# A change to a kernel

A Trainium2 kernel in raw Bass. Each change is traced through the code before it is run; then its result is given, and at the end why.

## The inputs

From the reference program:

~~~python
D_MODEL = 1024
BATCH = 1
SEQ = 256
DEPTH = 2
DEC_BATCH = 1
DEC_SEQ = 512
PAST_LEN = 128
N_MIXERS = 2
D_FF = 2816
FFN_RESIDUAL_WEIGHT = 0.5
CONV_WIDTH = 31
CONV_HALF = CONV_WIDTH // 2
N_HEADS = 8
QK_NOPE_DIM = 128
QK_ROPE_DIM = 64
V_HEAD_DIM = 128
Q_LORA_RANK = 384
KV_LORA_RANK = 256
ROPE_THETA = 10000.0
Q_BLOCK = 128
NORM_EPS = 1e-6
kernel_name = 'hybrid_conformer_mla_encoder'
_drawn_inputs = setup_inputs
def setup_inputs(seed: int = 0) -> dict:
    key = jax.random.key(seed)
    ks = iter(jax.random.split(key, 64))
    def w(shape, fan_in):
        return jax.random.normal(next(ks), shape, jnp.float32) * fan_in ** -0.5
    def g(n):
        return 1.0 + 0.01 * jax.random.normal(next(ks), (n,), jnp.float32)
    def b(n):
        return 0.01 * jax.random.normal(next(ks), (n,), jnp.float32)
    p = {}
    p['x_prompt'] = jax.random.normal(next(ks), (BATCH, SEQ, D_MODEL), jnp.float32)
    p['x_sample'] = jax.random.normal(next(ks), (DEC_BATCH, DEC_SEQ, D_MODEL), jnp.float32)
    def add_ffn(prefix):
        p[prefix + '_pre_g'] = g(D_MODEL)
        p[prefix + '_w_gate'] = w((D_MODEL, D_FF), D_MODEL)
        p[prefix + '_w_up'] = w((D_MODEL, D_FF), D_MODEL)
        p[prefix + '_w_down'] = w((D_FF, D_MODEL), D_FF)
        p[prefix + '_post_g'] = g(D_MODEL)
    add_ffn('l0_ffn1')
    p['l0_mix_pre_g'] = g(D_MODEL)
    p['l0_conv_w_pw1'] = w((D_MODEL, 2 * D_MODEL), D_MODEL)
    p['l0_conv_b_pw1'] = b(2 * D_MODEL)
    p['l0_conv_w_dw'] = w((CONV_WIDTH, D_MODEL), CONV_WIDTH)
    p['l0_conv_b_dw'] = b(D_MODEL)
    p['l0_conv_ln_g'] = g(D_MODEL)
    p['l0_conv_ln_b'] = b(D_MODEL)
    p['l0_conv_w_pw2'] = w((D_MODEL, D_MODEL), D_MODEL)
    p['l0_conv_b_pw2'] = b(D_MODEL)
    p['l0_mix_post_g'] = g(D_MODEL)
    add_ffn('l0_ffn2')
    add_ffn('l1_ffn1')
    p['l1_mix_pre_g'] = g(D_MODEL)
    p['l1_mla_w_dq'] = w((D_MODEL, Q_LORA_RANK), D_MODEL)
    p['l1_mla_q_norm_g'] = g(Q_LORA_RANK)
    p['l1_mla_w_uq'] = w((Q_LORA_RANK, N_HEADS * (QK_NOPE_DIM + QK_ROPE_DIM)), Q_LORA_RANK)
    p['l1_mla_w_dkv'] = w((D_MODEL, KV_LORA_RANK + QK_ROPE_DIM), D_MODEL)
    p['l1_mla_kv_norm_g'] = g(KV_LORA_RANK)
    p['l1_mla_w_uk'] = w((KV_LORA_RANK, N_HEADS * QK_NOPE_DIM), KV_LORA_RANK)
    p['l1_mla_w_uv'] = w((KV_LORA_RANK, N_HEADS * V_HEAD_DIM), KV_LORA_RANK)
    p['l1_mla_w_o'] = w((N_HEADS * V_HEAD_DIM, D_MODEL), N_HEADS * V_HEAD_DIM)
    p['l1_mix_post_g'] = g(D_MODEL)
    add_ffn('l1_ffn2')
    return p
def setup_inputs(seed=0):
    import zlib
    import numpy as np
    out = dict(_drawn_inputs(seed))
    spreads = {}
    factors = {'l0_ffn1_pre_g': 7.749,
     'l0_ffn1_post_g': 8.0,
     'l0_mix_pre_g': 7.321,
     'l0_conv_b_pw1': 4.33,
     'l0_conv_ln_g': 5.233,
     'l0_conv_ln_b': 4.063,
     'l0_mix_post_g': 7.168,
     'l0_ffn2_pre_g': 8.0,
     'l0_ffn2_post_g': 8.0,
     'l1_ffn1_pre_g': 8.0,
     'l1_ffn1_post_g': 8.0,
     'l1_mix_pre_g': 8.0,
     'l1_mla_q_norm_g': 8.0,
     'l1_mla_kv_norm_g': 8.0,
     'l1_mix_post_g': 64.0,
     'l1_ffn2_pre_g': 64.0,
     'l1_ffn2_post_g': 64.0,
     'l0_conv_b_dw': 4.219,
     'l0_conv_b_pw2': 3.575}
    for name, (base, spread) in spreads.items():
        noise = np.random.default_rng([zlib.crc32(name.encode()), seed]).standard_normal(out[name].shape)
        drawn = base * np.exp(spread * noise) if base else spread * noise
        out[name] = __import__('jax').numpy.asarray(drawn.astype(out[name].dtype))
    for name, factor in factors.items():
        out[name] = (out[name] * factor).astype(out[name].dtype)
    return out
~~~

## The kernel

This version passes the check below. Parts that the changes do not touch are left out, as marked.

~~~python
from contextlib import ExitStack
import concourse.bass as bass
from concourse import mybir
F32 = mybir.dt.float32
F32R = mybir.dt.float32r
I32 = mybir.dt.int32
ALU = mybir.AluOpType
ACT = mybir.ActivationFunctionType
AX_X = mybir.AxisListType.X
P = 128
D_MODEL = 1024
KT = D_MODEL // P
D_FF = 2816
PROMPT, SAMPLE = 256, 512
TOK = PROMPT + SAMPLE
TILES = TOK // P
HALF = TOK // 2
WIDE = 512
EPS = 1e-6
SUBS = ("ffn", "conv", "ffn", "ffn", "mla", "ffn")
CHUNKS = D_FF // P
FFN_BLOCKS = ((0, 4), (4, 2), (6, 4), (10, 4), (14, 4), (18, 4))
PLAIN = 4
# ... lines 24 to 31 stand in the diff
POOLED = [sum(g - 1 for g in POOL_TAPS[:c]) for c in range(CHAINS + 1)]
PAD = TAPS // 2
SEG = PROMPT + 2 * PAD
PADDED = SEG + SAMPLE + 2 * PAD
CONV_OUT = PADDED - 2 * PAD
PART = CONV_OUT // 2
CIN_SLOTS = 4
PHASES = 4
GROUP = P // PHASES
STEPS = 9
SPREAD = STEPS * PHASES
FAR = (PROMPT + 4 * PHASES) // PHASES
# ... lines 44 to 51 stand in the diff
QT, KVT = Q_RANK // P, KV_RANK // P
LAT = QT + KVT + 1
KV_COLS = KV_RANK + ROPE
PAIRS = HEADS // 2
SCALE = float(NOPE + ROPE) ** -0.5
# ... lines 57 to 70 left out
UNIT0, SLOT, LOADED, UNIT, SUM_NO = [], [], [], {}, {}
def place_units():
    for b, kind in enumerate(SUBS):
# ... lines 74 to 111 left out
def row_unit(b, c, h=0):
    if SUBS[b] == "ffn":
        return UNIT["row", b, c // 2 * 2, h]
    return UNIT0[b] + (2 * KT if SUBS[b] == "conv" else 15) + c
# ... lines 116 to 120 left out
VECS = _col
# ... lines 122 to 125 left out
PAIR_OUT = ((2, 2, 0, 1), (4, 5, 1, 0), (5, 6, 0, 0), (6, 7, 1, 1))
# ... lines 127 to 138 left out
class Plan:
# ... lines 140 to 145 left out
        self.up_start, self.up_end, self.out_start, self.out_end = [], [], [], []
        self.freed = {}
        self.clock = 0.0
# ... lines 149 to 151 left out
    def split(self):
        return TASKS[self.task][1] if self.task < len(TASKS) else UNITS
    def add(self, us, *step):
        self.steps.append(step)
        self.clock += us
# ... lines 157 to 159 left out
    def weights(self, ahead=7.0, until=None):
# ... lines 161 to 176 left out
def plan():
    s = Plan()
    def up(b, c, half, middle=()):
        q = s.q[b, c, half]
        s.weights(until=column_unit(b, c) + 1)
# ... lines 182 to 190 left out
        for c, half in order:
            s.q[b, c, half] = len(s.q)
    def down(b, n, t, h, j):
        c0, nc = blocks(b)[n]
# ... lines 195 to 197 left out
        s.weights(until=row_unit(b, c0 + nc - 1, h))
# ... lines 199 to 260 left out
    def convolution(b):
        dve = pool = s.clock
        at_d, at_p, inputs = [0, 0], [0, 0], [0]
        added = {}
        def splits(**until):
# ... lines 266 to 278 stand in the diff
                    at_p[:] = c + 1, 0
        def dve_until(clock):
            nonlocal dve
            while dve < clock and at_d[0] < inputs[0]:
                c, j = at_d
                if j < DVE_TAPS[c]:
                    s.add(0, "chain", c, j)
                    dve += 1.1
                    at_d[1] += 1
                else:
                    pool_until(dve)
                    if c not in added:
                        pool_until(1e9 if dve + 1.9 > clock else pool + 1e-9)
                        if c not in added:
                            dve = min(pool, clock)
                            continue
                    dve = max(dve, added[c]) + 1.3
                    s.add(0, "convolved", c)
                    at_d[:] = c + 1, 0
            dve = max(dve, clock)
        def on_dve(us, *step):
            nonlocal dve
            s.add(0, *step)
            dve += us
        def item(c, half):
# ... lines 304 to 337 stand in the diff
            pool_until(dve + 4)
            dve_until(dve + 2)
    def opening(b, order):
        for i, (c, half) in enumerate(order):
# ... lines 342 to 359 left out
    for b, kind in enumerate(SUBS):
# ... lines 361 to 409 left out
        else:
# ... lines 411 to 480 left out
            s.weights(until=row_unit(b, 3))
            for t in range(TILES):
                for h in range(2):
                    down(b, 0, t, h, 2 * t + h)
            s.weights(until=row_unit(b, 7))
            last_down(b)
# ... lines 487 to 493 stand in the diff
        def sbuf(name, shape, dt=F32):
            size = 4
            for n in shape[1:]:
                size *= n
            spot[name] = place[0]
            place[0] += (size + 31) // 32 * 32
            return nc.alloc_sbuf_tensor_at(name, shape, dt, offset=spot[name])
        def over(name, shape, offset, dt=F32):
            return nc.alloc_sbuf_tensor_at(name, shape, dt, offset=offset)
        def sem(name):
            return ctx.enter_context(nc.semaphore(name))
        x = sbuf("x", [P, TILES, D_MODEL])
        xn = sbuf("xn", [P, 2, KT, TOK], F32R)
# ... lines 507 to 517 left out
        rope = sbuf("rope", [P, TILES, 2, ROPE])
# ... lines 519 to 522 left out
        spare = (place[0] + 31) // 32 * 32
        room = nc.sbuf_usable_end - spare
# ... lines 525 to 533 left out
        assert room >= block_bytes + 3 * HALF * 4, room
        y_gained = over("y_gained", [P, D_MODEL], spot["xn"])
        cin = over("cin", [P, CIN_SLOTS, D_MODEL], spot["y"])
        co = over("co", [P, KT, TOK], spot["hid"])
        pacc = over("pacc", [P, 2, CONV_OUT], spare)
# ... lines 539 to 545 stand in the diff
        zs = over("zs", [P, 2, KT, P], spare + 2 * D_MODEL * 4)
        lat_tok = over("lat_tok", [P, TILES, Q_RANK + KV_RANK], spare)
        lat = over("lat", [P, 2, LAT, TOK], spot["y"], F32R)
        lat_g = over("lat_g", [P, Q_RANK + KV_RANK], spot["hid"] + 4 * TOK * 4)
        qn = over("qn", [P, 2, 2, TOK], spot["hid"] + 4 * TOK * 4, F32R)
        keys = over("keys", [P, TILES + 2, P], spot["hid"] + 4 * TOK * 4 + 2 * TOK * 4)
        kn = over("kn", [P, 2, 2, TOK], spot["w_hi"] + 4 * D_MODEL * 4, F32R)
        val = over("val", [P, 2, 2, TILES, VDIM], spot["w_stage"] + 4 * D_MODEL * 4, F32R)
        qr7 = [over("qr7_hi", [P, TOK], spot["g_pre"], F32R), over("qr7_lo", [P, TOK], spot["junk"], F32R)]
        probs = over("probs", [P, 3, SAMPLE], spare)
        pt = [[over("pt0_hi", [P, KEYS, 2 * P], spot["w_hi"] + 7 * D_MODEL * 4, F32R),
# ... lines 557 to 563 stand in the diff
        vec_loaded, ident_loaded, rope_loaded = sem("vec_loaded"), sem("ident_loaded"), sem("rope_loaded")
        pre_loaded, post_loaded, lat_g_loaded = sem("pre_loaded"), sem("post_loaded"), sem("lat_g_loaded")
        w_loaded = [sem(f"w_loaded{s}") for s in range(RING)]
        w_rounded, w_split = sem("w_rounded"), sem("w_split")
        up_full, act_done, prod_done, h_hi, up_done = (
            sem(n) for n in ("up_full", "act_done", "prod_done", "h_hi", "up_done"))
        out_full, y_done, y_sq, y_gain, x_done, x_sq = (
            sem(n) for n in ("out_full", "y_done", "y_sq", "y_gain", "x_done", "x_sq"))
        xn_ready, turn_full, turn_hi, turn_done = (
            sem(n) for n in ("xn_ready", "turn_full", "turn_hi", "turn_done"))
        newton = sem("newton")
        pair_full, pair_first, pair_sum, gate_done, pair_prod, pair_hi, pair_done = (sem(n) for n in (
            "pair_full", "pair_first", "pair_sum", "gate_done", "pair_prod", "pair_hi", "pair_done"))
# ... lines 577 to 585 stand in the diff
            sem(n) for n in ("lat_full", "lat_sq", "rope_part", "lat_done"))
        lat_turn_full, lat_hi, lat_turned = sem("lat_turn_full"), sem("lat_hi"), sem("lat_turned")
        blanks = sem("blanks")
        rq_full, rq_done, rq_turn_full, qr_hi, qr_done = (
            sem(n) for n in ("rq_full", "rq_done", "rq_turn_full", "qr_hi", "qr_done"))
        proj_full, proj_hi, proj_done = sem("proj_full"), sem("proj_hi"), sem("proj_done")
        s_full, s_max, s_nmax, s_exp, s_inv, p_done = (
            sem(n) for n in ("s_full", "s_max", "s_nmax", "s_exp", "s_inv", "p_done"))
        pt_full, pt_hi, pt_done = sem("pt_full"), sem("pt_hi"), sem("pt_done")
        pv_full, o_hi, o_done, stored = sem("pv_full"), sem("o_hi"), sem("o_done"), sem("stored")
# ... lines 596 to 601 left out
        def v(name, k):
            return vec[:, VEC[name] + k:VEC[name] + k + 1]
# ... lines 604 to 612 left out
        def sum_parts(b, i, part):
# ... lines 614 to 616 left out
            one, op, two = {1: ("21", ALU.add, "22"), 2: (1, ALU.subtract, "11"), 3: ("11", ALU.subtract, "21"),
# ... lines 618 to 632 left out
        def wait_free(engine, u):
# ... lines 634 to 636 left out
            if what == "up":
                engine.wait_ge(up_full, n)
# ... lines 639 to 661 left out
        def tap_in(c, j):
            return cin[:, c % CIN_SLOTS, j:j + CONV_OUT]
        def halves(t):
            return t.rearrange("p (a n) -> p a n", a=2)
        def taps_sum():
            return ps[:, 4:6, 0:PART]
        def phases(c):
            return cin[:, c % CIN_SLOTS, 0:PHASES * IN_N].rearrange("p (j n) -> p j n", j=PHASES)
        def sums_out(c):
# ... lines 671 to 676 stand in the diff
        LN_BANKS = (0, 2, 6)
        block = ctx.enter_context(nc.Block())
        @block.sync
        def _(sp):
            def row(to, n, loaded):
                sp.dma_start(to, rows[n:n + 1, :].broadcast_to([P, D_MODEL])).then_inc(loaded, 16)
            def load(u):
# ... lines 684 to 709 stand in the diff
            load_x(1)
            load_x(2)
            load(0)
# ... lines 713 to 721 left out
            sp.dma_start(vec[:, :], vectors).then_inc(vec_loaded, 16)
            sp.dma_start(rope[:, :, :, :], rope_in).then_inc(rope_loaded, 16)
            load(6)
            load(7)
            for u in [i for i in range(RING, UNITS) if LOADED[i]]:
                for b, kind in enumerate(SUBS):
# ... lines 728 to 730 left out
                    if u == middle and b > 0:
                        sp.wait_ge(y_gain, TILES * b)
                        row(g_post[:, :], POST_ROW + b, post_loaded)
                    if u == middle and kind != "mla" and b + 1 < len(SUBS):
                        sp.wait_ge(xn_ready, TILES * (b + 1))
# ... lines 736 to 742 stand in the diff
                if u == UNIT0[4] + LATENT_W:
                    sp.wait_ge(out_full, work.out_end[3])
                    sp.dma_start(lat_g[:, 0:Q_RANK], rows[Q_ROW:Q_ROW + 1, 0:Q_RANK].broadcast_to([P, Q_RANK])
                                 ).then_inc(lat_g_loaded, 16)
                    sp.dma_start(lat_g[:, Q_RANK:], rows[KV_ROW:KV_ROW + 1, 0:KV_RANK].broadcast_to([P, KV_RANK])
                                 ).then_inc(lat_g_loaded, 16)
                wait_free(sp, u)
# ... lines 750 to 764 stand in the diff
                sp.wait_ge(x_done, norm_no(5, t) + 1)
                sp.dma_start(y_out[toks(t), :], x[:, t, :]).then_inc(stored, 16)
            for h in range(2):
                sp.wait_ge(x_done, norm_no(5, TILES - 1) + 1 + h)
                sp.dma_start(y_out[toks(TILES - 1), half_row(h)], x[:, TILES - 1, half_row(h)]).then_inc(stored, 16)
            sp.wait_ge(stored, 16 * (TILES + 1))
# ... lines 771 to 844 left out
        def _(pe):
# ... lines 846 to 889 left out
            def down(b, n, t, h, j, d):
                c0, nc_ = blocks(b)[n]
# ... lines 892 to 901 left out
                else:
                    pe.wait_ge(o_done, 3 * (c0 + nc_ - 1) + t // 2 + 1)
# ... lines 904 to 912 left out
                for k in range(nc_):
                    if SUBS[b] == "ffn" and t in (0, 3) and h == 0:
                        if n == 0:
                            pe.wait_ge(up_done, work.q[b, k, t // 3] + 1)
                        elif k % 2 == 0:
                            pe.wait_ge(pair_done, 4 * (work.pairs[b, c0 + k, 1] // 2) + (3 if t == 0 else 4))
# ... lines 919 to 924 left out
            def turn(b, t):
                no = norm_no(b, t)
                pe.wait_ge(xn_ready, no + 1)
                for i in range(2):
                    if t in (2, 4) and b > 0:
                        pe.wait_ge(y_done, work.out_end[b - 1] - (2 if t == 2 else 0))
# ... lines 931 to 935 left out
                        mm = pe.transpose(ps[:, turn_bank(t) + i, k * P:(k + 1) * P],
                                          y[:, t, (4 * i + k) * P:(4 * i + k + 1) * P], ident[:, :])
                    mm.then_inc(turn_full, 1)
# ... lines 939 to 953 stand in the diff
                if t == 0:
                    pe.wait_ge(up_done, work.q[1, KT - 1, 1] + 1)
                    pe.wait_ge(conv_done, CHAINS)
# ... lines 957 to 966 stand in the diff
                        out, src = out[0:NEAR, :], co[:, k, 2 * t * PHASE_TOK:2 * t * PHASE_TOK + NEAR]
                    else:
                        src = co[:, k, (t - 2) * PHASE_TOK + NEAR:(t - 1) * PHASE_TOK]
# ... lines 970 to 979 left out
            def latent(which, t, i):
                pe.wait_ge(turn_done, 2 * norm_no(4, t + 1))
                pe.wait_ge(w_split, UNIT0[4] + (3 if which == "q" else 7))
                if i < 4:
                    pe.wait_ge(y_done, work.out_end[3] - 5 + i)
# ... lines 985 to 991 left out
            def lat_turn(which, t):
                pe.wait_ge(lat_done, work.lat[which, t] + 1)
                if t == 0:
                    pe.wait_ge(turn_done, 2 * norm_no(4, 5))
                else:
                    last = {3: ("q", 5), 4: ("kv", 2), 5: ("kv", 3)}.get(t, (which, t - 1)) if which == "kv" else (which, t - 1)
                    pe.wait_ge(lat_turned, work.lat_turn[last] + 1)
                bank, c0 = lat_bank(which, t), 0 if which == "q" else Q_RANK
# ... lines 1000 to 1003 left out
            def rope_q(t):
                pe.wait_ge(lat_turned, work.lat_turn["q", t] + 1)
                pe.wait_ge(w_split, UNIT0[4] + 8)
# ... lines 1007 to 1119 left out
        def _(act):
            def split(u):
# ... lines 1122 to 1127 left out
            def up(b, c, half, part, q):
# ... lines 1129 to 1132 left out
                if SUBS[b] == "conv":
                    if q - work.up_start[b] >= 2:
                        act.wait_ge(up_done, q - 1)
                    act.activation(act_out[:, q % 2, 0:HALF], ps[:, bank + 1, 0:HALF], ACT.Sigmoid,
                                   bias=v("b_pw1", KT + c)).then_inc(act_done, 1)
                else:
                    act.activation(act_out[:, q % 2, 0:HALF], ps[:, bank, 0:HALF], ACT.Silu).then_inc(act_done, 1)
            def take(b, c, half, q):
                c0 = max(s for s, _ in FFN_BLOCKS if s <= c)
# ... lines 1142 to 1144 left out
            def winograd(b, c, g, i, m):
# ... lines 1146 to 1151 left out
                elif i in (2, 4, 5, 6):
                    o = (2, 4, 5, 6).index(i)
                    _, n, chunk, half = PAIR_OUT[o]
# ... lines 1155 to 1157 left out
                    else:
                        act.wait_ge(pair_prod, 4 * no + o + 1)
                        act.activation(hid[:, 0, hid_chunk(c) + chunk, cols(half)], ps[:, PAIR_BANKS[1][i % 3], 0:HALF],
                                       ACT.Copy).then_inc(pair_hi, 1)
            def block_sum(b, n):
                i, part = SUM_STEPS[n]
                if part == "s":
                    act.wait_ge(sum_step, 16 * FFNS.index(b) + n + 1)
                    act.activation(sums[i][:, 0], raw_sums[i][:, 1], ACT.Copy).then_inc(sum_hi, 1)
            def spill(b, t):
                act.wait_ge(xn_ready, norm_no(b, t) + 1)
                act.dma_start(x_kept[toks(t), :], x[:, t, :]).then_inc(spilled, 16)
            def reload(b):
                act.wait_ge(pair_full, 7 * work.pairs[b, CHUNKS - 2, 1] + 4)
                for t in range(TILES):
                    act.dma_start(x[:, t, :], (x_kept if b > 0 else x_in)[toks(t), :]).then_inc(x_loaded[t], 16)
            squares = [(x_loaded[0], 0)]
            def squared(ins, done, n):
                ins.then_inc(done, 1)
                squares[0] = (done, n)
            def square(b, t):
                for h in range(2):
                    act.wait_ge(y_done, work.out_end[b] - 2 * (TILES - t) + h + 1)
                    act.wait_ge(*squares[0])
                    squared(act.activation(junk[:, half_row(h)], y[:, t, half_row(h)], ACT.Square,
                                           scale=square_scale(D_MODEL, factor(b)), accum_out=stat[:, 0, t, h:h + 1]),
# ... lines 1184 to 1198 left out
            def turn(b, t):
                for i in range(2):
                    act.wait_ge(turn_full, 2 * norm_no(b, t) + i + 1)
# ... lines 1202 to 1220 stand in the diff
                    act.wait_ge(ln_back, 2 * t + i + 1)
                    if t >= 2:
                        act.wait_ge(ln_done, 2 * (t - 1))
                    for k in range(4 * i, 4 * i + 4):
                        ins = act.activation(zs[:, t % 2, k, :], ps[:, base + i, k % 4 * P:(k % 4 + 1) * P],
                                             ACT.Silu, bias=v("ln_b", k), scale=v("ln_g", k))
                    ins.then_inc(ln_act, 1)
# ... lines 1228 to 1236 left out
            def lat_turn(which, t):
                k0, bank = 0 if which == "q" else QT, lat_bank(which, t)
                act.wait_ge(lat_turn_full, work.lat_turn[which, t] + 1)
                act.activation(lat[:, 0, k0:k0 + 3, toks(t)], ps[:, bank, 0:3 * P].rearrange(
                    "p (a n) -> p a n", a=3), ACT.Copy).then_inc(lat_hi, 1)
            def rope_turn(t):
                act.wait_ge(rq_turn_full, t + 1)
                for e, (hi, _) in enumerate(rope_places(t)):
                    for to, (p0, n) in hi:
                        ins = act.activation(to, turned_pairs(t, e, p0, n), ACT.Copy)
                ins.then_inc(qr_hi, 1)
            def proj(h, i):
                no, bank = 6 * h + i, 2 + i % 2
                act.wait_ge(proj_full, no + 1)
                if i < 2:
                    to, src = qn[:, h % 2, 0, cols(i)], ps[:, bank, 0:HALF]
                elif i < 4:
                    to, src = kn[:, h % 2, 0, cols(i - 2)], ps[:, bank, 0:HALF]
                else:
                    t0, nt = (0, 4) if i == 4 else (4, 2)
                    to = val[:, h % 2, 0, t0:t0 + nt, :]
                    src = ps[:, bank, 0:nt * P].rearrange("p (a n) -> p a n", a=nt)
                act.activation(to, src, ACT.Copy).then_inc(proj_hi, 1)
            def score(n):
# ... lines 1261 to 1264 left out
                act.activation(probs[:, n % 3, 0:nk], ps[:, n % 2, 0:nk], ACT.Exp, bias=soft[:, 1, n % 3:n % 3 + 1],
                               scale=SCALE, accum_out=soft[:, 2, n % 3:n % 3 + 1]).then_inc(s_exp, 1)
# ... lines 1267 to 1327 left out
        def _(dve):
# ... lines 1329 to 1378 left out
            def take(b, c, half, q):
                c0 = max(s for s, _ in FFN_BLOCKS if s <= c)
# ... lines 1381 to 1386 left out
            def winograd(b, c, g, i, m):
# ... lines 1388 to 1399 left out
                def low(o):
                    if g:
                        _, _, chunk, half = PAIR_OUT[o]
# ... lines 1403 to 1436 left out
            def block_sum(b, n):
# ... lines 1438 to 1447 left out
                out, one, two, op = sum_parts(b, i, part)
# ... lines 1449 to 1476 left out
            def scale(b, t):
# ... lines 1478 to 1481 left out
                dve.wait_ge(x_loaded[t], 16 * (FFNS.index(b) + 2))
                for h in range(2):
                    dve.wait_ge(y_gain, norm_no(b, t) + 1 + h)
# ... lines 1485 to 1505 left out
            def turn(b, t):
                for i in range(2):
                    dve.wait_ge(turn_hi, 2 * norm_no(b, t) + i + 1)
                    dst = [xn[:, j, 4 * i:4 * i + 4, toks(t)] for j in range(2)]
                    dve.tensor_tensor(dst[1], ps[:, turn_bank(t) + i, :].rearrange("p (a n) -> p a n", a=4),
                                      dst[0].bitcast(F32), ALU.subtract).then_inc(turn_done, 1)
# ... lines 1512 to 1518 stand in the diff
                    for f, n in ((0, PAD), (PAD + PROMPT, 2 * PAD), (SEG + PAD + SAMPLE, PAD)):
                        dve.memset(cin[:, slot, f:f + n], 0.0).then_inc(pads, 1)
                near, far = (cin[:, slot, f:f + n].rearrange("p (n i) -> p i n", i=PHASES)
                             for f, n in ((PAD, PROMPT), (SEG + PAD, SAMPLE)))
                gated(c, q, ((near, 0, PHASES, NEAR), (far[:, 0:1, :], PROMPT, 1, P)) if half == 0
                      else ((far[:, 1:, :], 0, PHASES - 1, P),))
            def gated(c, q, parts):
                for to, f, i, n in parts:
                    a, gate = (t[:, f:f + i * n].rearrange("p (i n) -> p i n", i=i)
                               for t in (ps[:, 2 * (q % 2), :], act_out[:, q % 2, :]))
                    ins = dve.scalar_tensor_tensor(to, a, v("b_pw1", c), gate, ALU.add, ALU.mult)
# ... lines 1530 to 1587 stand in the diff
                dve.wait_ge(ln_full, t + 1)
                for i in range(2):
                    dve.bn_stats(bn[:, t, 6 * i:6 * i + 6], ps[:, base + i, :]).then_inc(ln_stat, 1)
# ... lines 1591 to 1601 left out
            def roped(ins):
                parts[0] += 1
                ins.then_inc(rope_part, 1)
            def lat_norm(which, t):
                q, i = which == "q", work.lat[which, t]
                n, which_stat, c0 = Q_RANK if q else KV_RANK, 0 if q else 1, 0 if q else Q_RANK
                two = slice(t, t + 2)
# ... lines 1609 to 1622 left out
                for j in range(2):
                    ins = dve.scalar_tensor_tensor(lat_tok[:, t + j, c0:c0 + n], src[:, j, 0:n], both_c[j][7],
                                                   lat_g[:, c0:c0 + n], ALU.mult, ALU.mult)
                    if not q:
# ... lines 1627 to 1630 left out
                        ins = dve.tensor_tensor(keys[:, t + j, :].rearrange("p (o n) -> p o n", o=2), a, b_, ALU.add)
# ... lines 1632 to 1652 left out
            def rope_turn(t):
                dve.wait_ge(qr_hi, t + 1)
                for e, places in enumerate(rope_places(t)):
                    for (hi, (p0, n)), (lo, _) in zip(*places):
                        ins = dve.tensor_tensor(lo, turned_pairs(t, e, p0, n), hi.bitcast(F32), ALU.subtract)
                ins.then_inc(qr_done, 1)
            def proj(h, i):
                no, bank = 6 * h + i, 2 + i % 2
                dve.wait_ge(proj_hi, no + 1)
                if i < 2:
                    to, src = [qn[:, h % 2, j, cols(i)] for j in range(2)], ps[:, bank, 0:HALF]
                elif i < 4:
                    to, src = [kn[:, h % 2, j, cols(i - 2)] for j in range(2)], ps[:, bank, 0:HALF]
                else:
                    t0, nt = (0, 4) if i == 4 else (4, 2)
                    to = [val[:, h % 2, j, t0:t0 + nt, :] for j in range(2)]
# ... lines 1669 to 1683 left out
            def probs_turn(n):
                nt, j = Q_KEYS[n % 6][1] // P, n // 2
                dve.wait_ge(pt_hi, n + 1)
                to = [pt[j % 2][i][:, 0:nt, n % 2 * P:(n % 2 + 1) * P] for i in range(2)]
                dve.tensor_tensor(to[1], ps[:, 4 + n % 2, 0:nt * P].rearrange("p (a n) -> p a n", a=nt),
                                  to[0].bitcast(F32), ALU.subtract).then_inc(pt_done, 1)
            def value(j):
                q0 = j % 3 * 2 * P
                dve.wait_ge(o_hi, j + 1)
                dve.tensor_tensor(xn[:, 1, j // 3, q0:q0 + 2 * P], ps[:, 6 + j % 2, 0:2 * P],
                                  xn[:, 0, j // 3, q0:q0 + 2 * P].bitcast(F32), ALU.subtract).then_inc(o_done, 1)
            waited = [False, False]
            for kind, *at in work.steps:
# ... lines 1697 to 1722 left out
                elif kind == "glu":
                    glu(*at)
                elif kind == "chain":
# ... lines 1726 to 1733 stand in the diff
                    stats(*at)
                elif kind == "lat_norm":
                    lat_norm(*at)
# ... lines 1737 to 1756 left out
def kernel(**inputs):
# ... lines 1758 to 1776 left out
    for kind, pre in WEIGHT_SETS:
# ... lines 1778 to 1815 left out
    vectors = np.zeros((P, VECS), np.float32)
    def column(name, t):
        t = t.reshape(-1, P).T
        vectors[:, VEC[name]:VEC[name] + t.shape[1]] = t
    for name in ("b_pw1", "b_dw", "ln_g", "ln_b"):
# ... lines 1821 to 1837 stand in the diff
    rows[PW2_ROW] = a["l0_conv_b_pw2"]
    rows[Q_ROW, :Q_RANK] = a["l1_mla_q_norm_g"]
    rows[KV_ROW, :KV_RANK] = a["l1_mla_kv_norm_g"]
    freq = (10000.0 ** (-np.arange(0, ROPE, 2) / ROPE)).astype(np.float32)
    place = np.concatenate([phase_major(np.arange(n)) for n in (PROMPT, SAMPLE)]).astype(np.float32)
    angle = place[:, None] * freq[None, :]
    cos, sin = np.cos(angle), np.sin(angle)
    rope = np.stack([np.concatenate([cos, cos], 1), np.concatenate([-sin, sin], 1)], 1)
    rope = rope.reshape(TILES, P, 2, ROPE).transpose(1, 0, 2, 3)
# ... lines 1847 to 1853 stand in the diff
    kept = nc.dram_tensor("x_kept", (TOK, D_MODEL), F32, kind="Internal").ap()
    trunk(nc, *args, out, kept)
    got = np.asarray(run_bass_kernel_spmd(nc, [arrays], core_ids=[0]).results[0]["y_out"])
    return (np.ascontiguousarray(token_order(got[:PROMPT]))[None],
            np.ascontiguousarray(token_order(got[PROMPT:]))[None])
~~~

## The check

Each version is built for the chip and then run in the instruction-level simulator with its race detector on. The run must end, and the outputs must be finite and agree with the reference within bounds. A version can fail by a data race, a semaphore race, a deadlock, NaN or inf, wrong values, a read of memory that it has not written, or a refusal by the build. The simulator fills memory that was never written with NaN and refuses most reads of bytes that still belong to an earlier tile.

## Change 1, to the kernel above

~~~diff
--- before.py
+++ after.py
@@ -24,8 +24,9 @@
 FFNS = [b for b, kind in enumerate(SUBS) if kind == "ffn"]
 ROW_BLOCKS = ((0, 4), (4, 4))
 TAPS = 31
-CHAINS = 5
-POOL_TAPS = (11,) * CHAINS
+CHAINED_CHUNKS, SPREAD_CHUNKS = (0, 1, 2, 4, 6), (3, 5, 7)
+CHAINS = len(CHAINED_CHUNKS)
+POOL_TAPS = (9,) * CHAINS
 DVE_TAPS = [TAPS - g for g in POOL_TAPS]
 CHAINED = [sum(DVE_TAPS[:c]) for c in range(CHAINS + 1)]
 PRODUCTS = [sum(POOL_TAPS[:c]) for c in range(CHAINS + 1)]
@@ -44,8 +45,8 @@
 OUT_N = FAR + SAMPLE // PHASES
 IN_N = OUT_N + STEPS - 1
 NEAR, PHASE_TOK = PROMPT // PHASES, TOK // PHASES
-GROUPS = PHASES * (KT - CHAINS)
-SPREAD_IN = GROUPS * SPREAD + GROUP + GROUPS
+GROUPS = PHASES * len(SPREAD_CHUNKS)
+LATE = 6
 HEADS = 8
 NOPE, ROPE, VDIM = 128, 64, 128
 Q_RANK, KV_RANK = 384, 256
@@ -266,13 +267,13 @@
             nonlocal pool
             before_ = s.split
             s.weights(**until)
-            pool = max(pool, s.clock if s.split > before_ else 0) + 2.4 * (s.split - before_)
+            pool = max(pool, s.clock if s.split > before_ else 0) + 2.6 * (s.split - before_)
         def pool_until(clock):
             nonlocal pool
             while pool < clock and at_p[0] < inputs[0]:
                 c, k = at_p
                 s.add(0, "product", c, k)
-                pool += 1.85 if k > 0 else 0.9
+                pool += 2.05 if k > 0 else 0.9
                 at_p[1] += 1
                 if at_p[1] == POOL_TAPS[c]:
                     added[c] = pool
@@ -304,34 +305,32 @@
             up(b, c, half)
             pool_until(s.clock)
             dve_until(s.clock + 0.7)
-            while half == 0 and at_d[0] < c + 1 - CIN_SLOTS:
-                dve_until(dve + 1)
+            while half == 0 and c - CIN_SLOTS in CHAINED_CHUNKS and at_d[0] <= CHAINED_CHUNKS.index(c - CIN_SLOTS):
+                pool_until(dve + 4)
+                dve_until(dve + 2)
             on_dve(0.9, "glu", b, c, half, s.q[b, c, half])
             if half == 1:
-                inputs[0] = min(c + 1, CHAINS)
+                inputs[0] = sum(i <= c for i in CHAINED_CHUNKS)
             splits()
-        def taps(c):
-            for r in range(PHASES):
-                g = PHASES * (c - CHAINS) + r
-                s.add(3.05, "taps", c, r, g)
+        def taps(c, rs=range(PHASES)):
+            for r in rs:
+                s.add(3.0, "taps", c, r, PHASES * SPREAD_CHUNKS.index(c) + r)
                 pool_until(s.clock)
                 dve_until(s.clock)
-                if g + 2 < GROUPS:
-                    on_dve(1.3, "spread", g + 2)
                 if r % 2 == 1:
-                    on_dve(0.6, "gather", c, r // 2)
+                    on_dve(0.8, "gather", c, r // 2)
                 splits()
         item(0, 1)
         item(1, 1)
         for c in range(2, KT):
+            if c == 5:
+                taps(3, (0, 1))
             item(c, 0)
-            if c == CHAINS + 1:
-                for g in range(2):
-                    on_dve(1.3, "spread", g)
-                taps(CHAINS)
+            if c == 5:
+                taps(3, (2, 3))
             item(c, 1)
-        for c in range(CHAINS + 1, KT):
-            taps(c)
+        taps(5)
+        taps(7)
         s.add(0, "bring_last")
         splits(until=row_unit(b, 5))
         while at_d[0] < CHAINS:
@@ -487,7 +486,7 @@
         s.up_end.append(len(s.q))
         s.out_end.append(len(s.d))
     return s
-def trunk(nc, x_in, weights, vectors, rows, rope_in, spread_in, ident_in, y_out, x_kept):
+def trunk(nc, x_in, weights, vectors, rows, rope_in, spread_in, bias_in, ident_in, y_out, x_kept):
     work = plan()
     with ExitStack() as ctx:
         place, spot = [(nc.sbuf_base + 31) // 32 * 32], {}
@@ -539,7 +538,8 @@
         spread_w_at = (spare + 2 * CONV_OUT * 4 + 31) // 32 * 32
         spread_w = over("spread_w", [P, 2, SPREAD * GROUP], spread_w_at)
         spread_at = spread_w_at + 2 * SPREAD * GROUP * 4
-        spread_v = over("spread_v", [P, SPREAD_IN], spread_at)
+        late_spread_w = over("late_spread_w", [P, GROUPS - LATE, SPREAD * GROUP], spot["xn"])
+        out_bias = over("out_bias", [P, GROUPS], spread_at)
         phased = [over(f"phased{i}", [P, PHASES, IN_N], spot[n]) for i, n in enumerate(("g_pre", "g_post"))]
         tap_out = [t[:, 0:CONV_OUT] for t in (y[:, 4, :], y[:, 5, :], junk)]
         xh = over("xh", [P, 2, D_MODEL], spare)
@@ -557,7 +557,7 @@
                over("pt0_lo", [P, KEYS, 2 * P], spot["w_stage"] + 7 * D_MODEL * 4, F32R)],
               [over("pt1_hi", [P, KEYS, 2 * P], spare + 3 * SAMPLE * 4, F32R),
                over("pt1_lo", [P, KEYS, 2 * P], spare + 3 * SAMPLE * 4 + KEYS * 2 * P * 4, F32R)]]
-        assert room >= max(spread_at - spare + SPREAD_IN * 4, 4 * D_MODEL * 4,
+        assert room >= max(spread_at - spare + GROUPS * 4, 4 * D_MODEL * 4,
                            TILES * (Q_RANK + KV_RANK) * 4, 3 * SAMPLE * 4 + 2 * KEYS * 2 * P * 4), room
         ps = ctx.enter_context(nc.psum_tensor("ps", [P, 8, WIDE], F32))
         x_loaded = [sem(f"x_loaded{t}") for t in range(TILES)]
@@ -577,9 +577,10 @@
         sum_step, sum_hi, w_sum, spilled = (sem(n) for n in ("sum_step", "sum_hi", "w_sum", "spilled"))
         pads, taps_full, tap_done, product_done, pool_added, conv_done = (sem(n) for n in (
             "pads", "taps_full", "tap_done", "product_done", "pool_added", "conv_done"))
-        spread_loaded, spread_done, gathered = sem("spread_loaded"), sem("spread_done"), sem("gathered")
-        sent = [sem(f"sent{c}") for c in range(CHAINS, KT)]
-        brought = [sem(f"brought{c}") for c in range(CHAINS, KT)]
+        bias_loaded, gathered = sem("bias_loaded"), sem("gathered")
+        spread_loaded = [sem(f"spread_loaded{g}") for g in range(GROUPS)]
+        sent = [sem(f"sent{g}") for g in range(GROUPS)]
+        brought = [sem(f"brought{c}") for c in SPREAD_CHUNKS]
         ln_full, ln_stat, ln_xh, ln_back, ln_act, ln_hi, ln_done = (
             sem(n) for n in ("ln_full", "ln_stat", "ln_xh", "ln_back", "ln_act", "ln_hi", "ln_done"))
         lat_full, lat_sq, rope_part, lat_done = (
@@ -671,6 +672,8 @@
             return cin[:, c % CIN_SLOTS, 0:TOK].rearrange("p (r n) -> p r n", r=PHASES)
         def quarter(j):
             return slice(j * GROUP, (j + 1) * GROUP)
+        def spread_of(g):
+            return spread_w[:, g % 2, :] if g < LATE else late_spread_w[:, g - LATE, :]
         def out_place(c, r, q):
             i = PHASES - 1 - q
             return co[quarter(r), c, i * PHASE_TOK:(i + 1) * PHASE_TOK]
@@ -684,26 +687,34 @@
                 sp.dma_start(w_stage[:, SLOT[u], :], weights[WHERE[u]]).then_inc(w_loaded[SLOT[u]], 16)
             def load_x(t):
                 sp.dma_start(x[:, t, :], x_in[toks(t), :]).then_inc(x_loaded[t], 16)
-            def send(c):
-                to = phased[(c - CHAINS) % 2]
-                if c == CHAINS:
-                    sp.wait_ge(xn_ready, 2 * TILES)
-                    sp.wait_ge(y_gain, TILES)
-                if c >= CHAINS + 2:
-                    sp.wait_ge(taps_full, PHASES * (c - 1 - CHAINS))
-                sp.wait_ge(pads, 3 * (CIN_SLOTS + c - CHAINS + 1))
-                sp.wait_ge(up_done, work.q[1, c, 1] + 1)
-                for r in range(PHASES):
-                    for j in range(PHASES):
-                        sp.dma_start(to[quarter(j), r, :], phases(c)[quarter(r), j, :]).then_inc(sent[c - CHAINS], 16)
+            def load_spread(g):
+                if 2 <= g < LATE:
+                    sp.wait_ge(taps_full, g - 1)
+                elif g == LATE:
+                    sp.wait_ge(up_full, work.up_end[1])
+                sp.dma_start(spread_of(g), spread_in[g]).then_inc(spread_loaded[g], 16)
+            def send(c, r):
+                e = SPREAD_CHUNKS.index(c)
+                if r == 0:
+                    if e == 0:
+                        sp.wait_ge(xn_ready, 2 * TILES)
+                        sp.wait_ge(y_gain, TILES)
+                    elif e == 2:
+                        sp.wait_ge(taps_full, PHASES)
+                    sp.wait_ge(pads, 3 * (4 + e))
+                    sp.wait_ge(up_done, work.q[1, c, 1] + 1)
+                for j in range(PHASES):
+                    sp.dma_start(phased[e % 2][quarter(j), r, :], phases(c)[quarter(r), j, :]
+                                 ).then_inc(sent[PHASES * e + r], 16)
             def bring(c):
+                e = SPREAD_CHUNKS.index(c)
                 for a in range(2):
-                    sp.wait_ge(gathered, 2 * (c - CHAINS) + a + 1)
+                    sp.wait_ge(gathered, 2 * e + a + 1)
                     for r in (2 * a, 2 * a + 1):
                         if (c, r) == (KT - 1, PHASES - 1):
                             return
                         for q in range(PHASES):
-                            sp.dma_start(out_place(c, r, q), sums_out(c)[quarter(q), r, :]).then_inc(brought[c - CHAINS], 16)
+                            sp.dma_start(out_place(c, r, q), sums_out(c)[quarter(q), r, :]).then_inc(brought[e], 16)
             load_x(0)
             row(g_pre[:, :], PRE_ROW, pre_loaded)
             sp.dma_start(ident[:, :], ident_in).then_inc(ident_loaded, 16)
@@ -736,7 +747,9 @@
                         row(g_pre[:, :], PRE_ROW + b + 1, pre_loaded)
                 if u == UNIT0[1]:
                     sp.wait_ge(pair_done, 4 * (CHUNKS - PLAIN) // 2)
-                    sp.dma_start(spread_v[:, :], spread_in).then_inc(spread_loaded, 16)
+                    sp.dma_start(out_bias[:, :], bias_in).then_inc(bias_loaded, 16)
+                    load_spread(0)
+                    load_spread(1)
                 if u == UNIT0[2]:
                     sp.wait_ge(y_done, work.out_start[1] + 2 * TILES)
                     row(g_pre[:, :], PRE_ROW + 2, pre_loaded)
@@ -750,15 +763,26 @@
                 if u == row_unit(4, 4):
                     row(g_pre[:, :], PRE_ROW + 5, pre_loaded)
                 load(u)
-                if u == row_unit(1, 3):
-                    send(CHAINS)
-                    bring(CHAINS)
-                elif u == row_unit(1, 5):
-                    send(CHAINS + 1)
+                if u == UNIT0[1] + 15:
+                    for r in range(PHASES):
+                        send(3, r)
+                elif u == row_unit(1, 1):
+                    load_spread(2)
+                    load_spread(3)
+                elif u == row_unit(1, 3):
+                    load_spread(4)
+                    load_spread(5)
+                    bring(3)
+                    for r in range(PHASES):
+                        send(5, r)
                 elif u == row_unit(1, 7):
-                    send(CHAINS + 2)
-                    bring(CHAINS + 1)
-                    bring(CHAINS + 2)
+                    load_spread(6)
+                    load_spread(7)
+                    for r in range(PHASES):
+                        send(7, r)
+                        load_spread(8 + r)
+                    bring(5)
+                    bring(7)
                     row(g_pre[:, :], PW2_ROW, pre_loaded)
                     row(g_post[:, :], POST_ROW + 1, post_loaded)
             for t in range(TILES - 1):
@@ -939,15 +963,14 @@
             def taps(c, r, g):
                 if g == 0:
                     pe.wait_ge(turn_done, 2 * norm_no(2, 0))
-                if r == 0:
-                    pe.wait_ge(sent[c - CHAINS], 16 * PHASES * PHASES)
+                pe.wait_ge(sent[g], 16 * PHASES)
                 if g >= PHASES and r % 2 == 0:
                     pe.wait_ge(gathered, g // 2 - 1)
-                pe.wait_ge(spread_done, g + 1)
+                pe.wait_ge(spread_loaded[g], 16)
                 for m in range(STEPS):
                     mm = pe.matmul(ps[:, 6 + r // 2, r % 2 * 2 * P:r % 2 * 2 * P + OUT_N],
-                                   spread_w[:, g % 2, m * P:(m + 1) * P],
-                                   phased[(c - CHAINS) % 2][:, r, m:m + OUT_N], start=m == 0, stop=m == STEPS - 1)
+                                   spread_of(g)[:, m * P:(m + 1) * P],
+                                   phased[g // PHASES % 2][:, r, m:m + OUT_N], start=m == 0, stop=m == STEPS - 1)
                 mm.then_inc(taps_full, 1)
             def stats(t):
                 base = LN_BANKS[t % 3]
@@ -957,10 +980,10 @@
                 if t >= 3:
                     pe.wait_ge(ln_act, 2 * (t - 2))
                 for k in range(KT):
-                    if t == 0 and k >= CHAINS:
-                        pe.wait_ge(brought[k - CHAINS], 16 * PHASES * PHASES)
+                    if t == 0 and k in SPREAD_CHUNKS:
+                        pe.wait_ge(brought[SPREAD_CHUNKS.index(k)], 16 * PHASES * PHASES)
                     out = ps[:, base + k // 4, k % 4 * P:(k % 4 + 1) * P]
-                    if k < CHAINS:
+                    if k in CHAINED_CHUNKS:
                         src = co[:, k, toks(t)] if t < 2 else co[:, k, PROMPT + t - 2:TOK:PHASES]
                     elif t < 2:
                         pe.transpose(out, co[:, k, (2 * t + 1) * PHASE_TOK - NEAR:(2 * t + 1) * PHASE_TOK + NEAR], ident[:, :])
@@ -1202,19 +1225,19 @@
                     act.activation(xn[:, 0, 4 * i:4 * i + 4, toks(t)], ps[:, turn_bank(t) + i, :].rearrange(
                         "p (a n) -> p a n", a=4), ACT.Copy).then_inc(turn_hi, 1)
             def bring_last():
-                act.wait_ge(gathered, 2 * (KT - CHAINS))
+                act.wait_ge(gathered, 2 * len(SPREAD_CHUNKS))
                 for q in range(PHASES):
                     act.dma_start(out_place(KT - 1, PHASES - 1, q), sums_out(KT - 1)[quarter(q), PHASES - 1, :]
-                                  ).then_inc(brought[KT - 1 - CHAINS], 16)
+                                  ).then_inc(brought[-1], 16)
             def product(c, k):
-                n = PRODUCTS[c] + k
-                act.wait_ge(up_done, work.q[1, c, 1] + 1)
+                n, chunk = PRODUCTS[c] + k, CHAINED_CHUNKS[c]
+                act.wait_ge(up_done, work.q[1, chunk, 1] + 1)
                 act.wait_ge(*squares[0])
                 if n >= 3:
                     c_ = max(i for i in range(CHAINS) if PRODUCTS[i] <= n - 3)
                     act.wait_ge(pool_added, POOLED[c_] + max(n - 3 - PRODUCTS[c_], 1))
-                act.activation(tap_out[n % 3], tap_in(c, DVE_TAPS[c] + k), ACT.Copy,
-                               scale=v("w_dw", c * TAPS + DVE_TAPS[c] + k)).then_inc(product_done, 1)
+                act.activation(tap_out[n % 3], tap_in(chunk, DVE_TAPS[c] + k), ACT.Copy,
+                               scale=v("w_dw", chunk * TAPS + DVE_TAPS[c] + k)).then_inc(product_done, 1)
             def back(t):
                 base = LN_BANKS[t % 3]
                 for i in range(2):
@@ -1512,7 +1535,9 @@
             def glu(b, c, half, q):
                 slot = c % CIN_SLOTS
                 dve.wait_ge(act_done, q + 1)
-                if c >= CHAINS:
+                if half == 0 and c - CIN_SLOTS in CHAINED_CHUNKS:
+                    dve.wait_ge(conv_done, CHAINED_CHUNKS.index(c - CIN_SLOTS) + 1)
+                if c in SPREAD_CHUNKS:
                     glu_phased(c, half, q)
                     return
                 if half == 0 and c < CIN_SLOTS:
@@ -1530,58 +1555,51 @@
                 ins.then_inc(up_done, 1)
             def glu_phased(c, half, q):
                 if half == 0:
-                    dve.wait_ge(conv_done, c + 1 - CIN_SLOTS)
+                    if c - CIN_SLOTS in SPREAD_CHUNKS:
+                        dve.wait_ge(brought[SPREAD_CHUNKS.index(c - CIN_SLOTS)], 16 * PHASES * PHASES)
                     for n in (0, FAR, IN_N - PHASES):
                         dve.memset(phases(c)[:, :, n:n + PHASES], 0.0).then_inc(pads, 1)
                 near = phases(c)[:, :, PHASES:PHASES + NEAR]
                 far = phases(c)[:, :, FAR + PHASES:FAR + PHASES + P]
                 gated(c, q, ((near, 0, PHASES, NEAR), (far[:, 0:1, :], PROMPT, 1, P)) if half == 0
                       else ((far[:, 1:, :], 0, PHASES - 1, P),))
-            def spread(g):
+            def gather(c, a):
+                g = PHASES * SPREAD_CHUNKS.index(c) + 2 * a
+                dve.wait_ge(taps_full, g + 2)
                 if g == 0:
-                    dve.wait_ge(spread_loaded, 16)
-                if g >= 2:
-                    dve.wait_ge(taps_full, g - 1)
-                diagonal = spread_v[:, GROUPS * SPREAD:GROUPS * SPREAD + GROUP]
-                dve.tensor_tensor(spread_w[:, g % 2, :].rearrange("p (s n) -> p s n", s=SPREAD),
-                                  diagonal.rearrange("p (o n) -> p o n", o=1).broadcast_to([P, SPREAD, GROUP]),
-                                  spread_v[:, g * SPREAD:(g + 1) * SPREAD].rearrange("p (s o) -> p s o", o=1
-                                                                                     ).broadcast_to([P, SPREAD, GROUP]),
-                                  ALU.mult).then_inc(spread_done, 1)
-            def gather(c, a):
-                g = PHASES * (c - CHAINS) + 2 * a
-                dve.wait_ge(taps_full, g + 2)
-                at = GROUPS * SPREAD + GROUP + g
-                bias = spread_v[:, at:at + 2].rearrange("p (r o) -> p r o", o=1)
+                    dve.wait_ge(bias_loaded, 16)
+                bias = out_bias[:, g:g + 2].rearrange("p (r o) -> p r o", o=1)
                 src = ps[:, 6 + a, :].rearrange("p (r n) -> p r n", r=2)
                 for f, to, n in ((0, 0, PROMPT // PHASES), (FAR, PROMPT // PHASES, SAMPLE // PHASES)):
                     ins = dve.tensor_tensor(sums_out(c)[:, 2 * a:2 * a + 2, to:to + n], src[:, :, f:f + n],
                                             bias.broadcast_to([P, 2, n]), ALU.add)
                 ins.then_inc(gathered, 1)
             def chain(c, j):
-                w = v("w_dw", c * TAPS + j)
+                chunk = CHAINED_CHUNKS[c]
+                w = v("w_dw", chunk * TAPS + j)
                 if j == 0:
-                    dve.wait_ge(pads, 3 * min(c + 1, CIN_SLOTS))
-                    dve.wait_ge(up_done, work.q[1, c, 1] + 1)
+                    dve.wait_ge(pads, 3 * min(c + 1, 3))
+                    dve.wait_ge(up_done, work.q[1, chunk, 1] + 1)
                     if c == 0:
                         dve.wait_ge(y_done, work.out_end[0])
                     else:
                         dve.wait_ge(conv_done, c)
-                    ins = dve.tensor_scalar(taps_sum(), halves(tap_in(c, j)), w, None, ALU.mult)
+                    ins = dve.tensor_scalar(taps_sum(), halves(tap_in(chunk, j)), w, None, ALU.mult)
                 else:
                     dve.wait_ge(tap_done, CHAINED[c] + j)
-                    ins = dve.scalar_tensor_tensor(taps_sum(), halves(tap_in(c, j)), w, taps_sum(), ALU.mult, ALU.add)
+                    ins = dve.scalar_tensor_tensor(taps_sum(), halves(tap_in(chunk, j)), w, taps_sum(), ALU.mult, ALU.add)
                 ins.then_inc(tap_done, 1)
             def convolved(c):
+                chunk = CHAINED_CHUNKS[c]
                 dve.wait_ge(tap_done, CHAINED[c + 1])
                 dve.wait_ge(pool_added, POOLED[c + 1])
                 for to, n, a, f in ((0, PROMPT, 0, 0), (PROMPT, PART - SEG, 0, SEG), (PROMPT + PART - SEG, PART, 1, 0)):
-                    out, one, two = (co[:, c, to:to + n], pacc[:, c % 2, a * PART + f:a * PART + f + n],
+                    out, one, two = (co[:, chunk, to:to + n], pacc[:, c % 2, a * PART + f:a * PART + f + n],
                                      taps_sum()[:, a, f:f + n])
                     if to == 0:
                         out = out.rearrange("p (i n) -> p n i", i=PHASES)
                         one, two = (t.rearrange("p (n i) -> p n i", i=PHASES) for t in (one, two))
-                    ins = dve.scalar_tensor_tensor(out, one, v("b_dw", c), two, ALU.add, ALU.add)
+                    ins = dve.scalar_tensor_tensor(out, one, v("b_dw", chunk), two, ALU.add, ALU.add)
                 ins.then_inc(conv_done, 1)
             def stats(t):
                 base, c = LN_BANKS[t % 3], columns(0, t)
@@ -1726,8 +1744,6 @@
                     chain(*at)
                 elif kind == "convolved":
                     convolved(*at)
-                elif kind == "spread":
-                    spread(*at)
                 elif kind == "gather":
                     gather(*at)
                 elif kind == "stats":
@@ -1821,17 +1837,16 @@
         column(name, a["l0_conv_" + name])
     column("w_dw", a["l0_conv_w_dw"].reshape(TAPS, KT, P).transpose(1, 0, 2))
     w_dw, b_dw = a["l0_conv_w_dw"], a["l0_conv_b_dw"]
-    by_tap = np.zeros((PHASES, GROUP, GROUPS, SPREAD), np.float32)
+    spread = np.zeros((GROUPS, PHASES, GROUP, SPREAD, GROUP), np.float32)
     bias = np.zeros((PHASES, GROUP, GROUPS), np.float32)
+    own = np.arange(GROUP)
     for g in range(GROUPS):
-        c0 = CHAINS * P + g * GROUP
+        c0 = SPREAD_CHUNKS[g // PHASES] * P + g % PHASES * GROUP
         for j in range(PHASES):
             for n in range(SPREAD):
                 if 0 <= n + j - PHASES < TAPS:
-                    by_tap[j, :, g, n] = w_dw[n + j - PHASES, c0:c0 + GROUP]
+                    spread[g, j, own, n, own] = w_dw[n + j - PHASES, c0:c0 + GROUP]
             bias[j, :, g] = b_dw[c0:c0 + GROUP]
-    diagonal = np.concatenate([np.eye(GROUP, dtype=np.float32)] * PHASES)
-    spread = np.concatenate([by_tap.reshape(P, -1), diagonal, bias.reshape(P, -1)], 1)
     rows = np.zeros((ROWS, D_MODEL), np.float32)
     for i in range(6):
         rows[PRE_ROW + i], rows[POST_ROW + i] = a[PRE[i]], a[POST[i]]
@@ -1847,7 +1862,8 @@
     arrays = {"x_in": np.ascontiguousarray(np.concatenate([phase_major(a["x_prompt"][0]),
                                                                phase_major(a["x_sample"][0])])),
               "weights": units, "vectors": vectors, "rows": rows,
-              "rope_in": np.ascontiguousarray(rope.astype(np.float32)), "spread_in": spread, "ident_in": np.eye(P, dtype=np.float32)}
+              "rope_in": np.ascontiguousarray(rope.astype(np.float32)), "spread_in": spread.reshape(GROUPS, P, -1),
+              "bias_in": bias.reshape(P, GROUPS), "ident_in": np.eye(P, dtype=np.float32)}
     nc = bacc.Bacc("TRN2", target_bir_lowering=False, num_devices=1, dynamic_dma_scratch_size=1024)
     args = [nc.dram_tensor(n, t.shape, F32, kind="ExternalInput").ap() for n, t in arrays.items()]
     out = nc.dram_tensor("y_out", (TOK, D_MODEL), F32, kind="ExternalOutput").ap()
~~~

### Trace

1. Hunks in order.
- Constants: chained chunks become 0, 1, 2, 4, 6 and spread chunks 3, 5, 7. POOL_TAPS goes from 11 to 9, so DVE_TAPS is 22. GROUPS = 12, LATE = 6.
- Planner: new costs; `item` and `taps` reordered; "spread" steps dropped.
- `trunk` gains `bias_in`.
- `spread_v` is replaced by `late_spread_w` (over `xn`) and `out_bias`; the room assert changes.
- Semaphores: `spread_loaded[12]` and `sent[12]`, one per group; `brought[3]`; `spread_done` goes.
- `spread_of(g)` picks `spread_w` slot g%2 or the late buffer.
- SP: `load_spread`, `send(c, r)`, `bring(c)` and new places in the unit loop.
- PE `taps` waits per group; `stats` indexes by chunk list.
- ACT `product` and `bring_last`; DVE `glu`, `gather`, `chain`, `convolved` use the new chunk lists.
- Host: expanded spread weights and a bias array.

2. Sizes. SPREAD*GROUP = 36*32 = 1152 floats. `late_spread_w` is 6*1152*4 = 27648 bytes per partition; `xn` is 2*8*768*4 = 49152, so it fits. `out_bias` needs 48 bytes where `spread_v` needed more, so room does not grow. FAR = 272/4 = 68, OUT_N = 196, IN_N = 204. The matmul reads `m:m + OUT_N` with m up to 8, ending at 204. Shapes agree.

3. Host weights. `spread[g, j, own, n, own]` puts w_dw on the diagonal, [12, 4, 32, 36, 32], reshaped to [12, 128, 1152]. Partition is j*32+own and column is n*32+own, which matches the former product of diagonal and tap value. The argument order `spread_in, bias_in, ident_in` matches the dictionary. Values hold.

4. Pads. Chunks 0, 1, 2 give 9; phased 3, 5, 7 take it to 12, 15, 18. `sp.wait_ge(pads, 3 * (4 + e))` gives 12, 15, 18. Chain indices wait 3, 6, 9, 9, 9. Chunks 4 and 6 reuse slots 0 and 2, whose previous owners had the same layout, so the zeros remain. The counts agree.

5. Does `glu` overwrite a live slot? Chunks 4, 5, 6 wait `conv_done` for 1, 2, 3, which covers chunks 0, 1, 2. `convolved` waits `pool_added`, so ACT's reads are over too. Chunk 7 in slot 3 waits `brought[0]` at 256 before its memset. The old sums of chunk 3 have then left. Covered.

6. `load_spread`. Group 2 waits taps_full 1, group 5 waits 4: slot g%2 is free each time. Group 6 waits `up_full` at `up_end[1]`, so all conv up-projections have finished reading `xn`; groups 7 to 11 follow on the same queue after that wait. Later `xn` writes follow `stats(0)`, which waits every `brought`, hence every gather and tap. The printed reuse of `xn` is ordered, but the LN turn's writing lines are left out. The first `spread_w` load waits `pair_done` 36; other users of that spare region are in lines left out.

7. Hang? `send(3, r)` follows the load of unit +15, the last column unit. `taps(3)` stands after item 4 on PE, and unit +15 needs only an early column unit freed if RING is 8 or more (loads up to 7 precede the loop). `load_spread(2)` at row_unit(1,1) waits for tap 1, already fed. `bring(3)` stands at row_unit(1,3), before item 7's glu needs it. No cycle appears in printed lines, although RING itself is left out.

8. Now the split of `sent`. The removed wait was `pe.wait_ge(sent[c - CHAINS], 16 * PHASES * PHASES)` at r == 0: no tap of a chunk ran until all 16 transfers were complete. The new one is `pe.wait_ge(sent[g], 16 * PHASES)`, four transfers for one r. What else relied on the old wait? The sends read `phases(c)[quarter(r), j, :]`, which is cin slot c%4, columns j*204 to j*204+203, on partitions 32r to 32r+31. `gather` writes `sums_out(c)[:, 2 * a:2 * a + 2, ...]`, which is the same slot, all 128 partitions, columns r*192 onward.

9. By hand for chunk 3, a = 0: g = 0, `dve.wait_ge(taps_full, 2)`, then `bias_loaded`. taps_full 2 implies sent[0] and sent[1] at 64. The write covers columns 0 to 383 on partitions 0 to 127. The sends for r = 2 read partitions 64 to 95 at columns 0 to 203 (j = 0) and 204 to 407 (j = 1); r = 3 reads partitions 96 to 127 likewise. These bytes overlap. Does anything make DVE wait on sent[2] or sent[3]? Those are waited for only by PE in taps(3, 2) and taps(3, 3), whose increments take taps_full to 3 and 4. `gather(3, 0)` stops at 2. In DVE order it comes before item(5, 0), so no later wait helps.

10. Could SP issue order close it? All 16 copies leave one queue, with r = 0, 1 first. The Trainium skill's DMA page says completion is not FIFO per issuing engine, and that only the full semaphore count shows that all the data has landed. So sent[1] says nothing about the transfers of r = 2.

11. Chunk 7 is looser. SP runs `send(7, r)` then `load_spread(8 + r)` in turn. `gather(7, 0)` waits taps_full 10, needing sent[8], sent[9], spread_loaded[8] and [9]. `send(7, 2)` is issued only after load_spread(9) is issued, and its reads of slot 3 have no order with the gather's write. Chunk 5's sends are issued together, as chunk 3's are. With a = 1 the wait is g+2 = 4 in the chunk, so all four sent counts are covered; only a = 0 is exposed.

12. Other places. `phased[0]` reused by chunk 7 waits taps_full 4, so it is free. PSUM banks 6 and 7: for g >= 4 PE waits gathered g//2-1, which releases the bank. `brought[-1]` totals 16 transfers: 15 groups-and-quarters sets less one on SP plus four on ACT, 256 in all. `bias` broadcast keeps its old shape form.

13. Weighing. The missing order in steps 8 to 11 is present for chunks 3 and 7 whatever the timing, so a detector that works from ordering should report it at the first gather of chunk 3. Wrong values would need the DMA to be really late; a hang is not indicated. The forecast is a data race between the DVE gather's write to cin and the outstanding send reads of quarters 2 and 3.

Verdict before the run: it fails with a data race (chance of passing: 17 in 100).

### Result

The version failed with a data race.

~~~text
RaceCondition: Single-core race (core 0)
WRITE(cin_78) without proper synchronization with prior op READ(cin_78) that updates sent2 to 16, but this WRITE only waited on sent2 >= 0. The prior op is SDMA packets on HWDGE queue of SP (qSPDynamicHW) engines 0,1,2,3,4,5,6,7,8,9,10,11,12,13,14,15 (#105 on engine 0).
Prior Instruction I-290 :  SP DMACopy out=[dt.float32@phased0_84_set+408:[[816, 32], [1, 204]]] in=[dt.float32@cin_78_set+265216:[[4096, 32], [1, 204]]] queue=qSPDynamicHW mode=Copy oob_is_err=True cce_op=AluOpType.bypass single_packet=False ant_dge_precooked=False  update:S[sent2]+=16
Current Instruction I-24233 : DVE TensorTensor wait:S[bias_loaded]>=16 out=[dt.float32@cin_78_set+3072:[[4096, 128], [192, 2], [1, 64]]] in=[dt.float32@ps_set+3072:[[4096, 128], [256, 2], [1, 64]], dt.float32@out_bias_83_set:[[12, 128], [1, 2], [0, 64]]] op=AluOpType.add 
~~~

## Trying a fix

Steps 8 to 11 found this: the DVE write I-24233 is `gather(3, 0)`, and I-290 is a `send(3, 2)` copy that updates `sent2`, on which DVE waited only for 0. The fix gives the first gather of each spread chunk waits for its last two `sent` counts.

~~~diff
--- before.py
+++ after.py
@@ -1567,4 +1567,7 @@
                 g = PHASES * SPREAD_CHUNKS.index(c) + 2 * a
                 dve.wait_ge(taps_full, g + 2)
+                if a == 0:
+                    for n in range(g + 2, g + PHASES):
+                        dve.wait_ge(sent[n], 16 * PHASES)
                 if g == 0:
                     dve.wait_ge(bias_loaded, 16)
~~~

Each first gather now waits for counts 64 of groups g + 2 and g + 3; `taps_full` covers the other two through PE. A hang is unlikely: SP issues all four sends of chunks 3 and 5 together, and `load_spread(8)` onward has no wait. PE keeps its per-group waits. The remaining risk is a second fault in `xn` or `spare` reuse that left-out lines touch. Chance of passing: 86 in 100.

The patched version passed the check.

The passing check confirms the cause and clears the race; the patched version was not run on a chip. The patch cures the fault: `gather(c, 0)` now waits for the r = 2 and r = 3 copies, while PE keeps its per-group `sent[g]` waits. Of those copies it overwrites source bytes of j = 0 and 1 only; the copies of j = 2 and 3, which read columns 408 to 815, raise the same semaphores, so the wait for 64 includes them. The forecast's worry about `xn` and `spare` rested on left-out lines; no second fault showed.

## Why change 1 failed

A write must be ordered after every earlier read of its bytes has completed. The Trainium skill's DMA page gives the rule for transfers: one is done only at its full semaphore count, and completion is not FIFO per issuing engine. Before the change, PE's chunk-wide wait, passed to DVE through `taps_full`, protected the slot.

On a chip a late send could carry sums instead of inputs; for chunk 7 `send(7, 2)` need not even be issued yet. Chip timing was not run.

The trace in hindsight. The forecast was right. Steps 8 to 10 decided it: the trace asked what else had relied on the removed chunk-wide wait, compared the columns of read and write, and refused queue order as a substitute. The chunk 7 variant of step 11 was not run as a separate failure; the patched version's waits cover it.

One phrase of step 12 is false: "15 groups-and-quarters sets less one on SP plus four on ACT". SP brings r = 0, 1, 2 with four q each, 12 transfers, and ACT four, so 16 and 256.

Steps 6 and 7 rested partly on left-out lines: other users of the spare region, the LN turn's writes, and RING. The patched version leaves those lines as they were, and its check reported no fault there.

To carry over. When a wait for a whole batch of DMA transfers is split into per-part waits, list every later write into the transfers' source and every later access to their destination, and check that each is still ordered after all the parts whose bytes it touches.
